# Final norm and residual of the feed-forward phase: splitting the four late tiles into column halves, with new statistics rows, scratch and separate stores

A Trainium2 kernel in raw Bass, reviewed for correctness before it was run.

## The reference

~~~python
import math
import jax, jax.numpy as jnp
from jax import lax
import numpy as np
D_MODEL = 1024
BATCH = 1
SEQ = 1024
DEPTH = 1
DEC_BATCH = 8
DEC_SEQ = 8
PAST_LEN = 8192
PAGE_SIZE = 128
HEAD_DIM = 64
N_RET_HEADS = 8
N_ATT_HEADS = 8
RET_WIDTH = N_RET_HEADS * HEAD_DIM
ATT_WIDTH = N_ATT_HEADS * HEAD_DIM
MIX_WIDTH = RET_WIDTH + ATT_WIDTH
W_IN_COLS = 4 * RET_WIDTH + 3 * ATT_WIDTH
RET_CHUNK = 128
DIL_PATTERNS = ((128, 1), (512, 4), (2048, 16))
MAX_WINDOW = 2048
ATT_BLOCK = 128
N_BUCKETS = 32
MAX_DISTANCE = 2048
ROPE_BASE = 10000.0
D_FF = -(-8 * D_MODEL // (3 * 256)) * 256
NORM_EPS = 1e-6
GN_EPS = 1e-5
kernel_name = 'hymba_retention_dilated_swa_decoder_step'
def rmsnorm(x, g):
    xf = x.astype(jnp.float32)
    y = xf * lax.rsqrt(jnp.mean(xf * xf, axis=-1, keepdims=True) + NORM_EPS) * g.astype(jnp.float32)
    return y.astype(x.dtype)
def rope(x, pos):
    half = HEAD_DIM // 2
    inv = ROPE_BASE ** (-jnp.arange(0, HEAD_DIM, 2, dtype=jnp.float32) / HEAD_DIM)
    ang = pos.astype(jnp.float32)[:, None] * inv[None, :]
    cos = jnp.cos(ang)[None, :, None, :]
    sin = jnp.sin(ang)[None, :, None, :]
    xf = x.astype(jnp.float32)
    x1, x2 = xf[..., :half], xf[..., half:]
    return jnp.concatenate([x1 * cos - x2 * sin, x2 * cos + x1 * sin], axis=-1).astype(x.dtype)
def t5_bucket(dist):
    max_exact = N_BUCKETS // 2
    d_f = jnp.maximum(dist, 1).astype(jnp.float32)
    large = max_exact + (jnp.log(d_f / max_exact) / math.log(MAX_DISTANCE / max_exact)
                         * (N_BUCKETS - max_exact)).astype(jnp.int32)
    large = jnp.minimum(large, N_BUCKETS - 1)
    return jnp.where(dist < max_exact, dist, large)
def pattern_bias(rel_bias, dil, nk):
    dist = jnp.arange(nk + 1, dtype=jnp.int32) * dil
    return rel_bias[t5_bucket(dist)].astype(jnp.float32)
def retention_log_decay():
    return jnp.log1p(-jnp.exp2(-5.0 - jnp.arange(N_RET_HEADS, dtype=jnp.float32)))
def retention_chunk(S, q, k, v, log_g):
    C = q.shape[1]
    q, k, v = q.astype(jnp.float32), k.astype(jnp.float32), v.astype(jnp.float32)
    i = jnp.arange(C, dtype=jnp.float32)
    rel = i[:, None] - i[None, :]
    decay = jnp.where(rel[None] >= 0, jnp.exp(jnp.maximum(rel, 0.0)[None] * log_g[:, None, None]), 0.0)
    inner = jnp.einsum('bihd,bjhd->bhij', q, k) * decay[None]
    cross_decay = jnp.exp((i + 1.0)[:, None] * log_g[None, :])
    o = (jnp.einsum('bhij,bjhe->bihe', inner, v)
         + jnp.einsum('bihd,bhde->bihe', q, S) * cross_decay[None, :, :, None])
    k_decay = jnp.exp((C - 1.0 - i)[:, None] * log_g[None, :])
    S_new = (S * jnp.exp(C * log_g)[None, :, None, None]
             + jnp.einsum('bjhd,bjhe,jh->bhde', k, v, k_decay))
    return S_new, o
def retention_prompt(q, k, v, log_g):
    B, T, H, D = q.shape
    C = min(RET_CHUNK, T)
    nc = T // C
    to_chunks = lambda t: jnp.moveaxis(t.reshape(B, nc, C, H, D), 1, 0)
    S0 = jnp.zeros((B, H, D, D), jnp.float32)
    def step(S, inp):
        qc, kc, vc = inp
        return retention_chunk(S, qc, kc, vc, log_g)
    S_fin, outs = lax.scan(step, S0, (to_chunks(q), to_chunks(k), to_chunks(v)))
    return S_fin, jnp.moveaxis(outs, 0, 1).reshape(B, T, H, D)
def dilated_prompt_stats(q, k, v, bias_k, dil, nk):
    B, S, H, D = q.shape
    Ls = S // dil
    nb = -(-Ls // ATT_BLOCK)
    Lp = nb * ATT_BLOCK
    def sub(t):
        t = t.reshape(B, Ls, dil, H, D).transpose(0, 2, 1, 3, 4).reshape(B * dil, Ls, H, D)
        t = jnp.pad(t, ((0, 0), (0, Lp - Ls), (0, 0), (0, 0)))
        return t.reshape(B * dil, nb, ATT_BLOCK, H, D)
    def band(t):
        prev = jnp.pad(t, ((0, 0), (1, 0), (0, 0), (0, 0), (0, 0)))[:, :-1]
        return jnp.concatenate([prev, t], axis=2)
    qs = sub(q).astype(jnp.float32)
    kb = band(sub(k)).astype(jnp.float32)
    vb = band(sub(v)).astype(jnp.float32)
    qi = jnp.arange(ATT_BLOCK)[:, None]
    kj = jnp.arange(2 * ATT_BLOCK)[None, :]
    dist = ATT_BLOCK + qi - kj
    valid = (dist >= 0) & (dist <= nk)
    valid = valid[None] & ((jnp.arange(nb)[:, None, None] > 0) | (kj[None] >= ATT_BLOCK))
    bias = bias_k[jnp.minimum(jnp.maximum(dist, 0), nk)].transpose(2, 0, 1)
    s = jnp.einsum('bnqhd,bnkhd->bnhqk', qs, kb) + bias
    s = jnp.where(valid[None, :, None], s, -jnp.inf)
    m = jnp.max(s, axis=-1)
    p = jnp.exp(s - m[..., None])
    l = jnp.sum(p, axis=-1)
    acc = jnp.einsum('bnhqk,bnkhd->bnqhd', p, vb)
    def unsub(t):
        rest = t.shape[3:]
        t = t.reshape((B, dil, Lp) + rest)[:, :, :Ls]
        return jnp.swapaxes(t, 1, 2).reshape((B, S) + rest)
    return unsub(jnp.swapaxes(m, 2, 3)), unsub(jnp.swapaxes(l, 2, 3)), unsub(acc)
def dilated_sample_stats(q, k_all, v_all, bias_k, dil, nk, L):
    T = q.shape[1]
    idx = L + jnp.arange(T)[:, None] - jnp.arange(nk + 1)[None, :] * dil
    valid = idx >= 0
    idx_c = jnp.maximum(idx, 0)
    kg = jnp.take(k_all, idx_c, axis=1).astype(jnp.float32)
    vg = jnp.take(v_all, idx_c, axis=1).astype(jnp.float32)
    s = jnp.einsum('bthd,btkhd->bthk', q.astype(jnp.float32), kg) + bias_k.T[None, None]
    s = jnp.where(valid[None, :, None, :], s, -jnp.inf)
    m = jnp.max(s, axis=-1)
    p = jnp.exp(s - m[..., None])
    l = jnp.sum(p, axis=-1)
    acc = jnp.einsum('bthk,btkhd->bthd', p, vg)
    return m, l, acc
def combine_by_denominator(stats):
    m_all = jnp.max(jnp.stack([st[0] for st in stats]), axis=0)
    num = 0.0
    den = 0.0
    for m, l, acc in stats:
        w = jnp.exp(m - m_all)
        num = num + w[..., None] * acc
        den = den + w * l
    return num / den[..., None]
def decoder_layer(x, pos, ret_state, k_buf, v_buf, rel_bias, w_in, g_ret, w_out,
                  g_pre_mix, g_post_mix, g_pre_ffn, g_post_ffn, w_gu, w_down):
    B, T, _ = x.shape
    h = rmsnorm(x, g_pre_mix)
    z = h @ w_in
    R, A = RET_WIDTH, ATT_WIDTH
    rq = z[..., 0:R]
    rk = z[..., R:2 * R]
    rv = z[..., 2 * R:3 * R]
    rg = z[..., 3 * R:4 * R]
    aq = z[..., 4 * R:4 * R + A]
    ak = z[..., 4 * R + A:4 * R + 2 * A]
    av = z[..., 4 * R + 2 * A:4 * R + 3 * A]
    heads = lambda t, n: t.reshape(B, T, n, HEAD_DIM)
    log_g = retention_log_decay()
    rq = rope(heads(rq, N_RET_HEADS), pos)
    rk = rope(heads(rk, N_RET_HEADS), pos) * (HEAD_DIM ** -0.5)
    rv = heads(rv, N_RET_HEADS)
    if ret_state is None:
        S_new, ro = retention_prompt(rq, rk, rv, log_g)
    else:
        S_new, ro = retention_chunk(ret_state.astype(jnp.float32), rq, rk, rv, log_g)
    mu = jnp.mean(ro, axis=-1, keepdims=True)
    var = jnp.mean(jnp.square(ro - mu), axis=-1, keepdims=True)
    ro = (ro - mu) * lax.rsqrt(var + GN_EPS) * g_ret.astype(jnp.float32)[None, None]
    ro = ro.reshape(B, T, RET_WIDTH) * jax.nn.silu(rg.astype(jnp.float32))
    aq = heads(aq, N_ATT_HEADS) * (HEAD_DIM ** -0.5)
    ak = heads(ak, N_ATT_HEADS)
    av = heads(av, N_ATT_HEADS)
    stats = []
    if k_buf is None:
        for win, dil in DIL_PATTERNS:
            nk = win // dil
            stats.append(dilated_prompt_stats(aq, ak, av, pattern_bias(rel_bias, dil, nk), dil, nk))
        L = min(MAX_WINDOW, T)
        k_new, v_new = ak[:, T - L:], av[:, T - L:]
    else:
        L = k_buf.shape[1]
        k_all = jnp.concatenate([k_buf.astype(ak.dtype), ak], axis=1)
        v_all = jnp.concatenate([v_buf.astype(av.dtype), av], axis=1)
        for win, dil in DIL_PATTERNS:
            nk = win // dil
            stats.append(dilated_sample_stats(aq, k_all, v_all, pattern_bias(rel_bias, dil, nk), dil, nk, L))
        k_new, v_new = k_all[:, T:], v_all[:, T:]
    ao = combine_by_denominator(stats).reshape(B, T, ATT_WIDTH)
    mix = jnp.concatenate([ro.astype(x.dtype), ao.astype(x.dtype)], axis=-1) @ w_out
    x = x + rmsnorm(mix, g_post_mix)
    h = rmsnorm(x, g_pre_ffn)
    gu = h @ w_gu
    gate, up = gu[..., :D_FF], gu[..., D_FF:]
    f = (jax.nn.silu(gate) * up) @ w_down
    x = x + rmsnorm(f, g_post_ffn)
    return x, S_new.astype(x.dtype), k_new, v_new
def setup_inputs(seed: int = 0) -> dict:
    key = jax.random.key(seed)
    ks = jax.random.split(key, 20)
    f32 = jnp.float32
    L = min(MAX_WINDOW, PAST_LEN)
    nrm = lambda k, shape, s: jax.random.normal(k, shape, f32) * s
    gain = lambda k, shape: 1.0 + 0.05 * jax.random.normal(k, shape, f32)
    return {
        'x_prompt': nrm(ks[0], (BATCH, SEQ, D_MODEL), 1.0),
        'x_sample': nrm(ks[1], (DEC_BATCH, DEC_SEQ, D_MODEL), 1.0),
        'state_ret': nrm(ks[2], (DEPTH, DEC_BATCH, N_RET_HEADS, HEAD_DIM, HEAD_DIM), 1.0),
        'cache_k_win': nrm(ks[3], (DEPTH, DEC_BATCH, L, N_ATT_HEADS, HEAD_DIM), 1.0),
        'cache_v_win': nrm(ks[4], (DEPTH, DEC_BATCH, L, N_ATT_HEADS, HEAD_DIM), 1.0),
        'rel_bias': nrm(ks[5], (N_BUCKETS, N_ATT_HEADS), 0.5),
        'w_in': nrm(ks[6], (DEPTH, D_MODEL, W_IN_COLS), D_MODEL ** -0.5),
        'g_ret': gain(ks[7], (DEPTH, N_RET_HEADS, HEAD_DIM)),
        'w_out': nrm(ks[8], (DEPTH, MIX_WIDTH, D_MODEL), MIX_WIDTH ** -0.5),
        'g_pre_mix': gain(ks[9], (DEPTH, D_MODEL)),
        'g_post_mix': gain(ks[10], (DEPTH, D_MODEL)),
        'g_pre_ffn': gain(ks[11], (DEPTH, D_MODEL)),
        'g_post_ffn': gain(ks[12], (DEPTH, D_MODEL)),
        'w_gu': nrm(ks[13], (DEPTH, D_MODEL, 2 * D_FF), D_MODEL ** -0.5),
        'w_down': nrm(ks[14], (DEPTH, D_FF, D_MODEL), D_FF ** -0.5),
    }
def reference(x_prompt, x_sample, state_ret, cache_k_win, cache_v_win, rel_bias, w_in, g_ret,
              w_out, g_pre_mix, g_post_mix, g_pre_ffn, g_post_ffn, w_gu, w_down):
    pos_p = jnp.arange(x_prompt.shape[1], dtype=jnp.int32)
    pos_s = PAST_LEN + jnp.arange(x_sample.shape[1], dtype=jnp.int32)
    yp, ys = x_prompt, x_sample
    sp_l, kp_l, vp_l, ss_l, ks_l, vs_l = [], [], [], [], [], []
    for l in range(DEPTH):
        yp, sp, kp, vp = decoder_layer(yp, pos_p, None, None, None, rel_bias, w_in[l], g_ret[l],
                                       w_out[l], g_pre_mix[l], g_post_mix[l], g_pre_ffn[l],
                                       g_post_ffn[l], w_gu[l], w_down[l])
        ys, ss, ksn, vsn = decoder_layer(ys, pos_s, state_ret[l], cache_k_win[l], cache_v_win[l],
                                         rel_bias, w_in[l], g_ret[l], w_out[l], g_pre_mix[l],
                                         g_post_mix[l], g_pre_ffn[l], g_post_ffn[l], w_gu[l], w_down[l])
        sp_l.append(sp); kp_l.append(kp); vp_l.append(vp)
        ss_l.append(ss); ks_l.append(ksn); vs_l.append(vsn)
    return (yp, ys, jnp.stack(sp_l), jnp.stack(kp_l), jnp.stack(vp_l),
            jnp.stack(ss_l), jnp.stack(ks_l), jnp.stack(vs_l))
_drawn_inputs = setup_inputs
def setup_inputs(seed=0):
    import zlib
    import numpy as np
    out = dict(_drawn_inputs(seed))
    spreads = {}
    factors = {}
    for name, (base, spread) in spreads.items():
        noise = np.random.default_rng([zlib.crc32(name.encode()), seed]).standard_normal(out[name].shape)
        drawn = base * np.exp(spread * noise) if base else spread * noise
        out[name] = __import__('jax').numpy.asarray(drawn.astype(out[name].dtype))
    for name, factor in factors.items():
        out[name] = (out[name] * factor).astype(out[name].dtype)
    return out
~~~

## The kernel before

This version passed the check below.

Parts that the change does not touch are left out, as marked.

~~~python
import numpy as np
from contextlib import ExitStack
import concourse.bass as bass
from concourse import mybir
F32 = mybir.dt.float32
F32R = mybir.dt.float32r
ALU = mybir.AluOpType
ACT = mybir.ActivationFunctionType
AXX = mybir.AxisListType.X
D_MODEL, SEQ, DEC_B, DEC_T, PAST = 1024, 1024, 8, 8, 8192
HD, NH, NPAIR = 64, 8, 4
WID = NH * HD
ZC = 7 * WID
L = 2048
D_FF = 2816
NS = DEC_B * DEC_T
NTOK = SEQ + NS
KT = D_MODEL // 128
PT = SEQ // 128
TT = PT + 1
EPS, GN_EPS = 1e-6, 1e-5
NEG = -1e30
N_BUCKETS, MAX_DISTANCE = 32, 2048
WIDE, REST, STILES = 8, 1536, 11
TABW = 1152
TABC = 896 + 127
# ... lines 27 to 88 left out
SHARE = (L - DEC_T) // 60
# ... lines 90 to 96 left out
TAB_ROWS = 128
ORDER = (2, 0, 1, 3, 4, 5, 6)
ROTATED, GATED, SCALED = (1, 2), 3, 4
RING_Z = 4
class RetentionInputs:
    NAMES = (("gain_q", "c_gain_q"), ("gain_k", "c_gain_k"), ("mask", "c_mask"), ("mask_s", "c_mask_s"),
             ("final", "c_final"), ("last_s", "c_last_s"), ("chunk_s", "c_chunk_s"), ("bmask", "c_bmask"))
    def __init__(self, nc, ctx, A):
        sb = lambda n, s: ctx.enter_context(nc.sbuf_tensor(n, s, F32))
# ... lines 106 to 110 left out
        self.landed = [nc.alloc_semaphore(f"zr_landed{t}") for t in range(TT)]
        self.tab_landed = nc.alloc_semaphore("tab_landed")
# ... lines 113 to 121 left out
def in_projection(nc, A, z, h_hi, h_lo, ident, kept, tab_row, tab, ret):
    GROUPS = ZC // WID
    HK = KT // 2
# ... lines 125 to 131 left out
    with ExitStack() as ctx:
        sb = lambda n, s, d=F32: ctx.enter_context(nc.sbuf_tensor(n, s, d))
        ps = lambda n, s: ctx.enter_context(nc.psum_tensor(n, s, F32))
        sem = lambda n: nc.alloc_semaphore("p1_" + n)
# ... lines 136 to 142 left out
        THIRD = TABW // 3
# ... lines 144 to 464 left out
class DistanceTables:
    K, KEYS = N_BUCKETS + 1, STILES * 128
    rows = staticmethod(lambda g: 66 if g == 2 else 99)
    def __init__(self, nc, ctx, A, tab, bias_p, bias_s):
        sb = lambda n, s, d=F32: ctx.enter_context(nc.sbuf_tensor(n, s, d))
        sem = lambda n: nc.alloc_semaphore("p0_" + n)
# ... lines 471 to 475 left out
        self.ps = ctx.enter_context(nc.psum_tensor("table_ps", [128, 512], F32))
# ... lines 477 to 518 left out
def retention(nc, A, z, mix, ident, ret, state_p, tab, bias_p, bias_s, kept_on, stored, sout_ready, ahead):
    with ExitStack() as ctx:
        sb = lambda n, s, d=F32: ctx.enter_context(nc.sbuf_tensor(n, s, d))
        ps = lambda n, s: ctx.enter_context(nc.psum_tensor(n, s, F32))
        sem = lambda n: nc.alloc_semaphore("p2_" + n)
# ... lines 524 to 529 left out
        S = sb("S", [128, 2, NPAIR, 128])
# ... lines 531 to 549 left out
        SAMPLE = PT
# ... lines 551 to 819 left out
def prompt_attention(nc, A, z, mix_t, kept, bias, ident, q_n, k_n, qk_landed, clear, ahead, second_keys, spare, retained, state_s, S_out, sout_ready):
    UNITS, LAST = NPAIR * PT, NPAIR * PT - 1
    RING, PER_PAIR = 3, 28
# ... lines 823 to 833 left out
    with ExitStack() as ctx:
        sb = lambda n, s, d=F32: ctx.enter_context(nc.sbuf_tensor(n, s, d))
        ps = lambda n, s: ctx.enter_context(nc.psum_tensor(n, s, F32))
        sem = lambda n: nc.alloc_semaphore("p3_" + n)
        S, O_T = spare("S3", [128, 2, 2, SEQ]), sb("O_T", [128, 2, SEQ])
# ... lines 839 to 841 left out
        P_T = sb("P_T", [128, 2, 2, PT, 256])
# ... lines 843 to 1075 left out
def sample_attention(nc, A, z, mix_t, bias_s, ident, K, V_first, q_n, K_landed, V_landed, q_landed, out, w_b):
    RING, GROUPS, EARLY_KEYS = 4, 3, 7
    KEYS = STILES * 128
    PER = STILES + GROUPS
# ... lines 1080 to 1090 left out
    with ExitStack() as ctx:
        sb = lambda n, s, d=F32: ctx.enter_context(nc.sbuf_tensor(n, s, d))
        ps = lambda n, s: ctx.enter_context(nc.psum_tensor(n, s, F32))
        sem = lambda n: nc.alloc_semaphore("p4_" + n)
        V = (V_first, sb("V_second", [128, STILES, WID]))
        KT = sb("KT", [128, 2, NPAIR, KEYS])
        Q = sb("Q", [128, NPAIR, DEC_B, 32])
        E, P_T = sb("E4", [128, KEYS]), sb("P_T4", [128, STILES, 128])
        least, total, share = (sb(n, [128, DEC_B]) for n in ("least4", "total4", "share4"))
        O, O_T = sb("O4", [128, 128]), sb("O_T4", [128, NPAIR, NS])
# ... lines 1101 to 1289 left out
BASE = 17024
PIECE = 4 * D_MODEL
HELD = KT // 2
class Layout:
    W_A = BASE
    M_IN = W_A + 2 * HELD * PIECE
    W_B = M_IN + 4 * PIECE
    M_SPLIT = W_B + 2 * HELD * PIECE
    LATE = M_SPLIT + 4 * PIECE
    SMALL = LATE + 6 * PIECE
    SLOTS_HIGH = 143328
    H = SLOTS_HIGH + 4 * PIECE
    BLOCK, SUM = PIECE // 2, 4 * 4 * 384
    RAW, SLOTS_LOW = W_A, W_A + 4 * PIECE
    S1, T_D = M_IN, M_IN + 2 * SUM
    SILU = W_B
    F = SILU + 4 * 2 * NTOK
    HELD_SUMS = F + 4 * 2 * NTOK
    F_S = HELD_SUMS + 3 * 4 * 384
    S4 = F_S + 1024
    RAW_D = S4 + 2 * SUM
    T_GU = RAW_D + 2 * PIECE
    STAT = T_GU + 2 * BLOCK
    S2, S3 = LATE, LATE + 2 * SUM
    T_LAST = SMALL + 640
    SPARE = H
    G_POST, SQUARES, Y_SAMPLE, X_ROWS = W_B, W_B + PIECE, W_B + 2 * PIECE, W_B + 3 * PIECE
    Y_LATE, Y_EARLY = M_IN, LATE
    RAW_LAST = LATE + 4 * PIECE
CHUNKS = ((0, 384), (384, 384), (768, 320))
# ... lines 1320 to 1333 left out
class OutInputs:
    def __init__(self, nc, A, mix, mix_t):
# ... lines 1336 to 1345 left out
        self.w_landed = [nc.alloc_semaphore(f"w_landed{i}") for i in range(HELD)]
        self.m_landed, self.x_landed = ([nc.alloc_semaphore(f"{n}{i}") for i in range(2)] for n in ("m_landed", "ox_landed"))
        self.split_hi, self.split_lo = nc.alloc_semaphore("split_hi"), nc.alloc_semaphore("split_lo")
# ... lines 1349 to 1368 left out
class OutProjection:
    def __init__(self, nc, ctx, A, x_mid, h, ident, kept, inputs, w_b):
        at = lambda n, s, o, d=F32: nc.alloc_sbuf_tensor_at(n, s, d, offset=o)
        ps = lambda n, s: ctx.enter_context(nc.psum_tensor(n, s, F32))
        sem = lambda n: nc.alloc_semaphore("p5_" + n)
# ... lines 1374 to 1393 left out
    HK = KT // 2
# ... lines 1395 to 1531 left out
    def gain(self, dve, t):
        for q in range(2):
# ... lines 1534 to 1536 left out
            dve.tensor_tensor(self.hg[:, q], self.x_ps[q][:, :, :],
                              spread(self.gT[:, self.HK * q:self.HK * q + self.HK], [128, self.HK, 128]),
                              ALU.mult).then_inc(self.hg_ready, 1)
    def tensor(self, pe):
        def turn_mix(t):
# ... lines 1542 to 1554 left out
        def project(t):
            pe.wait_ge(self.m_lo_ready, t + 1)
            if t >= 2:
                pe.wait_ge(self.y_ready, t - 1)
            for c in range(0, D_MODEL, 512):
                for k in range(KT):
# ... lines 1561 to 1596 left out
PRODUCTS = 7
P1, P2, P6, P7, P5, P4, P3 = range(PRODUCTS)
class Count:
    GROUPS = D_FF // 256
    RING, FIRST, PER = 8, 8, 20
    END = FIRST + PER * (GROUPS - 1)
    SUMMED_AT = 4
    CLOSES = (1, 3, 4, 5, 6, 7, 8, 10)
    CHAINS = 2 * (GROUPS - 1)
# ... lines 1606 to 1627 left out
    @classmethod
    def ended(cls, pair):
        return cls.stepped(cls.GROUPS * P3 - 1) + pair + 1
    @classmethod
# ... lines 1632 to 1643 left out
def out_and_ffn(nc, A, z, x_mid, h, f_d, wt_d, ident, kept, inputs, w_b):
    HK, SUB, GROUPS = KT // 2, 2, Count.GROUPS
    LAST, RING, LEAD = GROUPS - 1, Count.RING, 6
    LATE_PAIRS = 2
    STEPS = GROUPS * P3
    PACED = [(24 + 5 * n // 3, 24 + 5 * (n + 1) // 3) for n in range(Count.CHAINS - 2)]
    EARLY_TILES, LATE_TILES = (3, 4, 5, 7), (0, 1, 2, 6)
    FINAL = (PT, 3, 4, 0, 5, 1, 7, 2, 6)
# ... lines 1652 to 1655 left out
    with ExitStack() as ctx:
        at = lambda n, s, o, d=F32: nc.alloc_sbuf_tensor_at(n, s, d, offset=o)
        ps = lambda n, s: ctx.enter_context(nc.psum_tensor(n, s, F32))
        out = OutProjection(nc, ctx, A, x_mid, h, ident, kept, inputs, w_b)
        sem = lambda n: nc.alloc_semaphore("p6_" + n)
# ... lines 1661 to 1679 left out
        last_places = [Layout.H + i * PIECE for i in range(17)] + [Layout.S4 + i * PIECE for i in range(5)]
        last_hi = [at(f"last_hi{i}", [128, 512], o, F32R) for i, o in enumerate(last_places)]
        last_lo = [at(f"last_lo{i}", [128, 512], o + Layout.BLOCK, F32R) for i, o in enumerate(last_places)]
        raw_last = [at(f"raw_last{i}", [128, 2, 512], Layout.RAW_LAST + i * PIECE) for i in range(2)]
        y = {t: at(f"y{t}", [128, D_MODEL], Layout.Y_LATE + i * PIECE) for i, t in enumerate(EARLY_TILES)}
        y |= {t: at(f"y{t}", [128, D_MODEL], Layout.Y_EARLY + i * PIECE) for i, t in enumerate(LATE_TILES)}
        y[PT] = at("y_s", [128, D_MODEL], Layout.Y_SAMPLE)
        g_post, squares = at("g_post6", [128, D_MODEL], Layout.G_POST), at("squares6", [128, D_MODEL], Layout.SQUARES)
        x_m = [at(f"x_m{i}", [128, D_MODEL], Layout.X_ROWS + i * PIECE) for i in range(2)]
        stat, mhalf = at("stat6", [128, 3, TT], Layout.STAT), at("mhalf6", [128, 1], Layout.STAT + 128)
        gate_ps, up_ps = ([out.y_ps[1 - i][:, c:c + 512] for i in range(2)] for c in (0, 512))
        chain_a, chain_b, rest_ps = gate_ps[0], up_ps[0], (gate_ps[1], up_ps[1])
        flat = lambda bank: bank.rearrange("p k n -> p (k n)")
        sample_ps = (flat(out.m_ps), flat(ps("d_ps", [128, 4, 128])))
        pair_a = (flat(out.x_ps[0]), flat(out.x_ps[1]), gate_ps[1], gate_ps[0])
        pair_b = (up_ps[0], up_ps[1], *sample_ps)
        raw_landed, step_landed = [sem(f"raw_landed{i}") for i in range(2)], [sem(f"step_landed{i}") for i in range(4)]
        last_landed, x_landed = [sem(f"last_landed{i}") for i in range(2)], [sem(f"x_landed{i}") for i in range(2)]
        (first_landed, down_landed, g_landed, f_stored, f_sum_stored, t_stored, y_stored) = map(
            sem, ("first_landed", "down_landed", "g_landed", "f_stored", "f_sum_stored", "t_stored", "y_stored"))
        (half_set, s2_formed, s_formed, s3_formed, s_hi_ready, s3_hi_ready, s_ready, s3_ready) = map(
            sem, ("half_set", "s2_formed", "s_formed", "s3_formed", "s_hi_ready", "s3_hi_ready", "s_ready", "s3_ready"))
        (hi_ready, lo_ready, t_ready, done, held_ready, silu_ready, c_ready, f_ready, f_s_hi, f_s_ready, f_sum_ready,
         t_down_ready) = map(sem, ("hi_ready", "lo_ready", "t_ready", "done", "held_ready", "silu_ready", "c_ready", "f_ready",
                                   "f_s_hi", "f_s_ready", "f_sum_ready", "t_down_ready"))
        (sample_low, folded, y_copied, y_added, last_hi_ready, last_lo_ready, squared, mean_ready, rstd_ready, scaled,
         y_ready) = map(sem, ("sample_low", "folded", "y_copied", "y_added", "last_hi_ready", "last_lo_ready", "squared",
                              "mean_ready", "rstd_ready", "scaled", "y_ready"))
        first_rows = {k: (h.hi[k], h.lo[k]) for k in h.hi}
        moving = {P1: first_rows[0, 0], P2: first_rows[1, 0], P4: first_rows[1, 1], P6: (s_hi[1], s_lo[1]),
                  P7: (s_hi[2], s_lo[2]), P5: (s_hi[0], s_lo[0]), P3: (s_hi[3], s_lo[3])}
        blocks_of = lambda t: t[:, :].rearrange("p (k n) -> p k n", k=HK)
        part_of = lambda hh, q, sub: raw[hh][:, HK * q:HK * q + HK, 128 * sub:128 * sub + 128]
        f_cols = {0: ((0, 384, 0),), 1: ((512, 384, 0),), 2: ((384, 128, 0), (896, 192, 128))}
        c_cols = lambda c: slice(CHUNKS[c][0], CHUNKS[c][0] + CHUNKS[c][1])
        early, late = slice(512, 1024), slice(0, 512)
        def gate_up_source(g, hh, i):
            return (part_of(hh, 0, 0), part_of(hh, 1, 0), t2[:, :, :], part_of(hh, 0, 1), t3[:, :, :], part_of(hh, 0, 0),
# ... lines 1718 to 1736 left out
        with nc.Block() as block:
            @block.sync
            def _(sp):
# ... lines 1740 to 1769 left out
                def load_operands(p, g, dst, landed):
# ... lines 1771 to 1778 left out
                    else:
                        sp.wait_ge(t_stored, 64 * g + 64)
                        sp.dma_start(dst[:, 1, :], wt_d[{P7: 0, P6: 1, P4: 2, P5: 3}[p], g]).then_inc(landed, 16)
                def load_step(s):
                    if s < 4:
# ... lines 1784 to 1787 left out
                def load_last(g):
                    if g >= 2:
                        sp.wait_ge(last_lo_ready, 2 * g - 2)
                    else:
                        sp.wait_ge(done, made(LAST, 1, 10))
                    load_operands(P3, g, raw_last[g % 2], last_landed[g % 2])
                def load_x(i):
                    t = FINAL[i]
                    if i >= 2:
                        sp.wait_ge(y_ready, i - 1)
                    sp.dma_start(x_m[i % 2][at_rows(t), :], x_mid[t * 128:t * 128 + tile_rows(t), :]).then_inc(x_landed[i % 2], 16)
                out.sync(sp, load_first)
                for hh in range(2):
# ... lines 1801 to 1833 left out
                sp.wait_ge(c_ready, 3 * Count.CHAINS)
                sp.dma_start(g_post[:, :], A["g_post_ffn"][0].partition_broadcast(128)).then_inc(g_landed, 16)
                load_x(0)
                load_x(1)
                for s in range(8, STEPS):
                    load_step(s)
                    if s >= GROUPS * P5 + 4 and s % 2 == 0:
                        load_last((s - GROUPS * P5 - 4) // 2)
                load_last(LAST - 1)
                load_last(LAST)
                for i, t in enumerate(FINAL):
                    sp.wait_ge(y_ready, i + 1)
                    to = (A["y_prompt"][0, t * 128:t * 128 + 128, :] if t < PT
                          else A["y_sample"].rearrange("b t d -> (b t) d"))
                    sp.dma_start(to, y[t][at_rows(t), :]).then_inc(y_stored, 16)
                    if i + 2 < TT:
                        load_x(i + 2)
                sp.wait_ge(y_stored, 16 * TT)
            @block.gpsimd
            def _(pool):
                def copies(n, m):
                    for i in range(n, m):
                        copy_windows(pool, A, kept, i * SHARE, SHARE)
                def root(i):
                    t = FINAL[i]
                    pool.wait_ge(mean_ready, i + 1)
                    pool.tensor_tensor(stat[:, 2, t:t + 1], stat[:, 1, t:t + 1], mhalf[:, :], ALU.pow).then_inc(rstd_ready, 1)
                out.gpsimd(pool)
                pool.memset(mhalf[:, :], -0.5).then_inc(half_set, 1)
                pool.memset(stat[:, :, :], 1.0).then_inc(half_set, 1)
                out.low(pool, PT)
# ... lines 1865 to 1871 left out
                for g in range(1, LAST):
                    for hh in range(2):
                        pool.wait_ge(done, made(g, hh, 1))
                        copies(*PACED[2 * g - 2 + hh])
                pool.wait_ge(half_set, 2)
                root(0)
                for p in range(6):
                    pool.wait_ge(done, stepped(GROUPS * p + 7 if p < 4 else GROUPS * p - 3))
                    copies(54 + p, 55 + p)
                for i in range(1, TT):
# ... lines 1882 to 1884 left out
            def _(act):
                def split(n):
                    if n >= RING:
                        act.wait_ge(done, Count.used(n - RING))
                    if n < Count.FIRST:
                        if n < 4:
# ... lines 1891 to 1914 left out
                def unit(u):
                    sub, c = divmod(u, 3)
                    n = CHUNKS[c][1]
                    act.wait_ge(done, u + 1)
                    act.activation(silu[:, sub, c_cols(c)], gate_ps[u % 2][:, 0:n], ACT.Silu).then_inc(silu_ready, 1)
                def sample_high(g, sub):
                    act.wait_ge(f_ready, 6 * g + ((3, 6) if g == 0 else (2, 5))[sub])
                    if g:
                        act.wait_ge(done, summed(g - 1, 3))
                    act.copy(f_s[:, sub, 0:NS], f[:, sub, SEQ:NTOK]).then_inc(f_s_hi, 1)
                def hold(g, hh, k):
                    c = Count.chain(g, hh)
                    act.wait_ge(done, made(g, hh, (0, 4, 6)[k]))
                    if c:
                        act.wait_ge(c_ready, 3 * c - 3 + (1, 3, 2)[k])
# ... lines 1930 to 1934 left out
                def silu_of_bank(g, j, product, bank, sub, chunk):
                    act.wait_ge(done, made(g, 0, product))
                    act.wait_ge(f_ready, 6 * g)
                    act.activation(silu[:, sub, c_cols(chunk)], bank[:, 0:CHUNKS[chunk][1]], ACT.Silu).then_inc(silu_ready, 1)
                def copy_pairs(product, first, tiles, cols):
                    for i in range(4):
                        act.wait_ge(done, stepped(GROUPS * product + LAST, i))
                        act.copy(y[tiles[i]][:, cols], pair_a[i]).then_inc(y_copied, 1)
                def split_last(m):
                    g = m // 2
                    act.wait_ge(last_landed[g % 2], 32 * (g // 2) + 32)
                    if m == 0:
                        act.wait_ge(f_sum_stored, 64 * GROUPS)
                        act.wait_ge(t_stored, 64 * GROUPS)
                        act.wait_ge(lo_ready, down(LAST, 3) + 1)
                    act.copy(last_hi[m][:, :], raw_last[g % 2][:, m % 2, :]).then_inc(last_hi_ready, 1)
                def square(i):
                    t = FINAL[i]
                    if t == PT:
                        act.wait_ge(folded, 2)
                    elif t in EARLY_TILES:
                        act.wait_ge(y_copied, 13 + EARLY_TILES.index(t))
                        act.wait_ge(y_added, 5 + EARLY_TILES.index(t))
                    else:
                        act.wait_ge(y_added, 9 + LATE_TILES.index(t))
                    if i:
                        act.wait_ge(squared, i)
                    rows = at_rows(t)
                    act.activation(squares[rows, :], y[t][rows, :], ACT.Square, accum_out=stat[rows, 0, t:t + 1]).then_inc(squared, 1)
                out.scalar(act, lambda eng, p: (split(2 * p), split(2 * p + 1)))
                act.wait_ge(half_set, 2)
                unit(0)
                out.high(act, PT)
                for n in range(4, 8):
                    split(n)
                unit(1)
                unit(2)
# ... lines 1972 to 2021 left out
                for s in range(STEPS):
                    if s == Count.SUMMED_AT:
                        for m in range(4):
                            split_ahead(down(LAST, m) + LEAD)
                        act.wait_ge(done, summed(LAST, 3))
                        act.wait_ge(f_stored, 48 * GROUPS)
                        act.wait_ge(f_sum_ready, 4 * GROUPS)
# ... lines 2029 to 2034 left out
                    if s == STEPS - 1:
                        split_last(2 * GROUPS - 2)
                        split_last(2 * GROUPS - 1)
                    if s == 8:
                        square(0)
                    if s == GROUPS * P1 + LAST:
                        copy_pairs(P1, 0, LATE_TILES, slice(0, 512))
                    if s == GROUPS * P6 + LAST:
                        copy_pairs(P6, 4, LATE_TILES, slice(512, 1024))
                    if s == GROUPS * P7 + LAST:
                        act.wait_ge(t_stored, 64 * GROUPS)
                        copy_pairs(P7, 8, EARLY_TILES, slice(512, 1024))
                    if s == GROUPS * P4 + LAST:
                        copy_pairs(P4, 12, EARLY_TILES, slice(0, 512))
                for i in range(1, TT):
                    square(i)
            @block.vector
            def _(dve):
                def low(n):
# ... lines 2054 to 2070 left out
                def add_gate(g, k, product, sub, chunk):
                    dve.wait_ge(done, made(g, 0, product))
                    dve.wait_ge(held_ready, 3 * Count.chain(g, 0) + (1, 3, 2)[k])
                    dve.tensor_tensor(silu[:, sub, c_cols(chunk)], chain_b[:, 0:384], held[:, (0, 2, 1)[k], :], ALU.add).then_inc(c_ready, 1)
                def add_up(g, k, product, j, sub, chunk):
                    to = slice(f_cols[chunk][0][0], f_cols[chunk][0][0] + 384)
                    c = Count.chain(g, 1)
                    dve.wait_ge(done, made(g, 1, product))
                    dve.wait_ge(held_ready, 3 * c + (1, 3, 2)[k])
                    dve.tensor_tensor(f[:, sub, to], chain_b[:, 0:384], held[:, (0, 2, 1)[k], :], ALU.add).then_inc(c_ready, 1)
                    dve.wait_ge(c_ready, 3 * c + k + 1)
                    dve.wait_ge(silu_ready, 6 * g + j + 1)
                    dve.tensor_tensor(f[:, sub, to], f[:, sub, to], silu[:, sub, c_cols(chunk)], ALU.mult).then_inc(f_ready, 1)
                def third(g, hh):
                    c = Count.chain(g, hh)
# ... lines 2086 to 2089 left out
                    dve.wait_ge(t_ready, 4 * c + 1)
                    dve.tensor_tensor(t2[:, :, :], t3[:, :, :], part_of(hh, 0, 0), ALU.add).then_inc(t_ready, 1)
                def fourth(g, hh):
                    c = Count.chain(g, hh)
# ... lines 2094 to 2099 left out
                def sums_of_f(g):
# ... lines 2101 to 2103 left out
                    else:
                        dve.wait_ge(s_ready, 3)
                        dve.wait_ge(s3_formed, 3)
                    dve.tensor_tensor(f_sums[0][:, :], f[:, 0, early], f[:, 1, early], ALU.add).then_inc(f_sum_ready, 1)
                    dve.wait_ge(f_sum_ready, 4 * g + 1)
                    dve.tensor_tensor(f_sums[1][:, :], f_sums[0][:, :], f[:, 0, late], ALU.subtract).then_inc(f_sum_ready, 1)
                    dve.wait_ge(f_sum_ready, 4 * g + 2)
                    dve.tensor_tensor(f_sums[2][:, :], f[:, 1, late], f_sums[1][:, :], ALU.subtract).then_inc(f_sum_ready, 1)
                    dve.tensor_tensor(f_sums[3][:, :], f[:, 0, late], f[:, 0, early], ALU.subtract).then_inc(f_sum_ready, 1)
                def differences_of_down(g):
                    dve.wait_ge(down_landed, 16 * g + 16)
# ... lines 2115 to 2118 left out
                    dve.wait_ge(t_down_ready, 4 * g + 1)
                    dve.tensor_tensor(t_down[1][:, :], t_down[0][:, :], raw_d[:, 0, left], ALU.add).then_inc(t_down_ready, 1)
                    dve.wait_ge(t_down_ready, 4 * g + 2)
                    dve.tensor_tensor(t_down[2][:, :], raw_d[:, 1, left], t_down[1][:, :], ALU.subtract).then_inc(t_down_ready, 1)
                    dve.tensor_tensor(t_down[3][:, :], raw_d[:, 0, right], raw_d[:, 0, left], ALU.subtract).then_inc(t_down_ready, 1)
                def add_pairs(product, first, tiles, copied):
                    for i in range(4):
                        dve.wait_ge(done, stepped(GROUPS * product + LAST, i))
                        dve.wait_ge(y_copied, copied + i + 1)
                        cols = slice(0, 512) if product == P2 else slice(512, 1024)
                        dve.tensor_tensor(y[tiles[i]][:, cols], y[tiles[i]][:, cols], pair_b[i], ALU.add).then_inc(y_added, 1)
                def low_last(m):
                    dve.wait_ge(last_hi_ready, m + 1)
                    dve.tensor_tensor(last_lo[m][:, :], raw_last[m // 2 % 2][:, m % 2, :], last_hi[m][:, :].bitcast(F32),
                                      ALU.subtract).then_inc(last_lo_ready, 1)
                def finish(i):
                    t = FINAL[i]
                    rows = at_rows(t)
                    dve.wait_ge(squared, i + 1)
                    dve.tensor_scalar(stat[rows, 1, t:t + 1], stat[rows, 0, t:t + 1], 1.0 / D_MODEL, EPS,
                                      ALU.mult, ALU.add).then_inc(mean_ready, 1)
                    dve.wait_ge(rstd_ready, i + 1)
                    dve.scalar_tensor_tensor(y[t][rows, :], y[t][rows, :], stat[rows, 2, t:t + 1], g_post[rows, :],
                                             ALU.mult, ALU.mult).then_inc(scaled, 1)
                    dve.wait_ge(scaled, i + 1)
                    dve.wait_ge(x_landed[i % 2], 16 * (i // 2) + 16)
                    dve.tensor_tensor(y[t][rows, :], y[t][rows, :], x_m[i % 2][rows, :], ALU.add).then_inc(y_ready, 1)
                def difference_of_rows():
                    hi, lo = ((part[0, 0][:, :, :].bitcast(F32), part[0, 1][:, :, :].bitcast(F32)) for part in (h.hi, h.lo))
                    dve.tensor_tensor(s_sum[2][:, :, :], *hi, ALU.subtract).then_inc(s3_formed, 1)
                    dve.tensor_tensor(s_rest[2][:, :, :], *lo, ALU.subtract).then_inc(s3_formed, 1)
                    dve.wait_ge(s3_formed, 2)
                    dve.tensor_tensor(s_sum[2][:, :, :], s_sum[2][:, :, :], s_rest[2][:, :, :], ALU.add).then_inc(s3_formed, 1)
                def low_of_difference():
                    dve.wait_ge(s3_hi_ready, 1)
                    dve.tensor_tensor(s_lo[2][:, :, :], s_sum[2][:, :, :], s_hi[2][:, :, :].bitcast(F32), ALU.subtract).then_inc(s3_ready, 1)
                def sums_of_rows():
                    (a21, a22), (a21_lo, a22_lo) = ((part[0, 1][:, :, :].bitcast(F32), part[1, 1][:, :, :].bitcast(F32)) for part in (h.hi, h.lo))
                    dve.tensor_tensor(s_sum[0][:, :, :], a21, a22, ALU.add).then_inc(s2_formed, 1)
                    dve.tensor_tensor(s_rest[0][:, :, :], a21_lo, a22_lo, ALU.add).then_inc(s2_formed, 1)
                    dve.wait_ge(s2_formed, 2)
                    dve.tensor_tensor(s_sum[0][:, :, :], s_sum[0][:, :, :], s_rest[0][:, :, :], ALU.add).then_inc(s2_formed, 1)
                def less_first_rows():
                    a11, a11_lo = (part[0, 0][:, :, :].bitcast(F32) for part in (h.hi, h.lo))
# ... lines 2163 to 2166 left out
                def second_rows_less():
# ... lines 2168 to 2170 left out
                    dve.wait_ge(s2_formed, 5)
                    dve.tensor_tensor(s_sum[3][:, :, :], s_rest[3][:, :, :], a12_lo, ALU.add).then_inc(s_formed, 1)
                def low_of_sum(n, i):
                    dve.wait_ge(s_hi_ready, n + 1)
# ... lines 2175 to 2204 left out
                for g in range(1, GROUPS):
# ... lines 2206 to 2221 left out
                    for i in range(8):
                        low_ahead(gate_up(g, 1, i) + LEAD)
                        if i == 1:
                            dve.wait_ge(f_stored, 48 * g)
                            dve.wait_ge(f_sum_ready, 4 * g)
                            add_up(g, 0, 2, 0, 0, 0)
                            dve.wait_ge(done, made(g, 1, 3))
                            times(g, 1, rest_ps[0], 0, 2)
                        if i == 2 and g < LAST:
# ... lines 2231 to 2238 left out
                        if i == 6:
                            dve.wait_ge(done, made(g, 1, 8))
                            times(g, 3, chain_a, 0, 1)
                        if i == 7:
                            dve.wait_ge(done, made(g, 1, 9))
                            times(g, 4, rest_ps[1], 1, 2)
                            add_up(g, 2, 10, 5, 1, 0)
                    sample_low_part(g, 1)
                for s in range(STEPS):
                    if s == 2:
                        sums_of_f(LAST)
                    if s == Count.SUMMED_AT:
                        for m in range(4):
                            low_ahead(down(LAST, m) + LEAD)
                        for c in range(2):
                            cols = slice(512 * c, 512 * c + 512)
                            dve.wait_ge(sample_low, c + 1)
                            dve.tensor_tensor(y[PT][0:NS, cols], sample_ps[c][0:NS, :], y[PT][0:NS, cols], ALU.add).then_inc(folded, 1)
                    low_ahead(Count.step(s) + LEAD)
                    low_ahead(Count.step(s) + 1 + LEAD)
                    if s >= GROUPS * P5 + 2:
                        low_last(s - GROUPS * P5 - 2)
                    if s == STEPS - 1:
                        low_last(2 * GROUPS - 2)
                        low_last(2 * GROUPS - 1)
                    if s == 9:
                        dve.wait_ge(half_set, 2)
                        dve.wait_ge(g_landed, 16)
                        finish(0)
                    if s == GROUPS * P2 + LAST:
                        add_pairs(P2, 0, LATE_TILES, 0)
                    if s == GROUPS * P5 + LAST:
                        add_pairs(P5, 4, EARLY_TILES, 8)
                finish(1)
                finish(2)
                for i in range(4):
                    t = LATE_TILES[i]
                    dve.wait_ge(done, ended(i))
                    dve.wait_ge(y_copied, 4 + i + 1)
                    dve.tensor_tensor(y[t][:, early], y[t][:, early], pair_b[i], ALU.add).then_inc(y_added, 1)
                    finish(FINAL.index(t))
                    if i < 2:
                        finish(FINAL.index(EARLY_TILES[2 + i]))
            @block.tensor
            def _(pe):
                def first_unit(u):
                    sub, c = divmod(u, 3)
                    n = CHUNKS[c][1]
                    if u >= 2:
                        pe.wait_ge(f_ready, u - 1)
                    else:
                        pe.wait_ge(out.y_ready, PT + u)
                    out.rows_ready(pe, min(3 * u + 2, PT))
                    for hh, bank in enumerate((gate_ps, up_ps)):
                        if (u, hh) == (1, 1):
                            out.turn(pe, PT)
                        for k in range(KT):
# ... lines 2296 to 2298 left out
                            for m, (w, x) in enumerate(((w_hi, x_hi), (w_hi, x_lo), (w_lo, x_hi))):
                                mm = pe.matmul(bank[u % 2][:, 0:n], w, x, start=(k, m) == (0, 0), stop=(k, m) == (KT - 1, 2))
                    mm.then_inc(done, 1)
                def product(n, bank, x, fresh):
                    x_hi, x_lo = x
                    cols = x_hi.shape[2]
                    for k in range(HK):
                        w_hi, w_lo = (s[n % RING][:, 128 * k:128 * k + 128] for s in (slot_hi, slot_lo))
                        for m, (w, v) in enumerate(((w_hi, x_hi), (w_hi, x_lo), (w_lo, x_hi))):
                            mm = pe.matmul(bank[:, 0:cols], w, v[:, k, :], start=fresh and (k, m) == (0, 0),
                                           stop=(k, m) == (HK - 1, 2), skip_group_check=True)
                    mm.then_inc(done, 1)
                def sample_products(g):
                    pe.wait_ge(f_s_ready, 2 * g + 2)
                    for m in range(4):
# ... lines 2314 to 2316 left out
                        for e, w in enumerate((slot_hi, slot_lo)):
                            mm = pe.matmul(sample_ps[c], f_s[:, sub, :], w[n % RING][:, :], start=(g, sub, e) == (0, 0, 0),
                                           stop=(g, sub, e) == (LAST, 1, 1), skip_group_check=True)
                        mm.then_inc(done, 1)
                def chain(g, hh):
                    c = Count.chain(g, hh)
# ... lines 2323 to 2367 left out
                def pair_free(p, i):
# ... lines 2369 to 2374 left out
                    elif p == P6:
                        pe.wait_ge(y_copied, i + 1)
                    elif p == P7:
                        pe.wait_ge(y_copied, 4 + i + 1)
                    elif p == P5:
                        pe.wait_ge(y_added, i + 1)
                    elif p == P4:
                        pe.wait_ge(y_copied, 8 + i + 1)
                    elif p == P3:
                        pe.wait_ge(y_added, 4 + i + 1)
                def pair_products(bank, i, f_hi, f_lo, w_hi, w_lo, fresh, ends):
                    own = slice(128 * i, 128 * i + 128)
# ... lines 2387 to 2389 left out
                def step(s):
# ... lines 2391 to 2394 left out
                    for i in range(4):
# ... lines 2396 to 2399 left out
                        if g == LAST or i == 3:
                            mm.then_inc(done, 1)
                def last_product(i):
                    pair_free(P3, i)
                    for g in range(GROUPS):
                        if i == 0:
                            pe.wait_ge(last_lo_ready, 2 * g + 2)
                        mm = pair_products(pair_b[i], i, last_hi[2 * g], last_lo[2 * g], last_hi[2 * g + 1], last_lo[2 * g + 1],
                                           False, g == LAST)
                    mm.then_inc(done, 1)
                out.tensor(pe)
                for u in range(6):
# ... lines 2412 to 2423 left out
OUTPUTS = {
# ... lines 2425 to 2428 left out
def hymba_layer(nc, A):
    scratch = lambda n, s: nc.dram_tensor(n, s, F32, kind="Internal").ap()
# ... lines 2431 to 2436 left out
    kept = nc.alloc_semaphore("kept")
    with nc.sbuf_tensor("ident", [128, 128], F32) as ident, ExitStack() as for_retention:
# ... lines 2439 to 2441 left out
        with nc.cleanup_on_exit():
            with nc.sbuf_tensor("h_hi", [128, KT, SEQ + 2 * NS], F32R) as h_hi, \
                 nc.sbuf_tensor("h_lo", [128, KT, SEQ], F32R) as h_lo:
                in_projection(nc, A, z, h_hi, h_lo, ident, kept, tab_row, tab, ret)
        sems = lambda name, n: [nc.alloc_semaphore(f"{name}{i}") for i in range(n)]
        qk_landed, padded = nc.alloc_semaphore("qk_landed"), nc.alloc_semaphore("padded")
        K_landed, V_landed = sems("K_landed", 2), sems("V_landed", 2)
        q_landed = nc.alloc_semaphore("q_landed")
        with_2_3, with_2_4, with_3_4 = ExitStack(), ExitStack(), ExitStack()
        hold = lambda life, side, name, shape, dtype=F32: life.enter_context(nc.sbuf_tensor(name, shape, dtype, side=side))
# ... lines 2452 to 2456 left out
        sout_ready = nc.alloc_semaphore("sout_ready")
        retained = [nc.alloc_semaphore(n) for n in ("mix_stored0", "mix_stored1", "state_stored")]
# ... lines 2459 to 2461 left out
        K, V = hold(with_3_4, "right", "K", [128, 2, STILES, WID]), hold(with_3_4, "right", "V_first", [128, STILES, WID])
# ... lines 2463 to 2479 left out
        with nc.sbuf_tensor("out_inputs", [128, (Layout.W_B - Layout.W_A) // 4], F32):
# ... lines 2481 to 2484 left out
def kernel(**inputs):
# ... lines 2486 to 2490 left out
    A = {n: nc.dram_tensor(n, a.shape, mybir.dt.from_np(a.dtype), kind="ExternalInput").ap() for n, a in arrays.items()}
    for n, shape in OUTPUTS.items():
        A[n] = nc.dram_tensor(n, shape, F32, kind="ExternalOutput").ap()
# ... lines 2494 to 2497 left out
~~~

## The change

The four tiles of `LATE_TILES` get their columns 0–511 well before columns 512–1023, which wait for the last product. The change squares the finished half and multiplies it by the gain during the P6 steps. After the last product only the other half still needs squaring and scaling. The two sums of squares are then merged, each half is finished by one fused multiply-add with the residual row, and each half is stored as soon as it is ready.

~~~diff
--- before.py
+++ after.py
@@ -1685,9 +1685,10 @@
         y |= {t: at(f"y{t}", [128, D_MODEL], Layout.Y_EARLY + i * PIECE) for i, t in enumerate(LATE_TILES)}
         y[PT] = at("y_s", [128, D_MODEL], Layout.Y_SAMPLE)
         g_post, squares = at("g_post6", [128, D_MODEL], Layout.G_POST), at("squares6", [128, D_MODEL], Layout.SQUARES)
         x_m = [at(f"x_m{i}", [128, D_MODEL], Layout.X_ROWS + i * PIECE) for i in range(2)]
-        stat, mhalf = at("stat6", [128, 3, TT], Layout.STAT), at("mhalf6", [128, 1], Layout.STAT + 128)
+        stat, mhalf = at("stat6", [128, 5, TT], Layout.STAT), at("mhalf6", [128, 1], Layout.STAT + 512)
+        scaled_late = [at(f"scaled_late{j}", [128, 512], Layout.RAW + j * Layout.BLOCK) for j in range(4)]
         gate_ps, up_ps = ([out.y_ps[1 - i][:, c:c + 512] for i in range(2)] for c in (0, 512))
         chain_a, chain_b, rest_ps = gate_ps[0], up_ps[0], (gate_ps[1], up_ps[1])
         flat = lambda bank: bank.rearrange("p k n -> p (k n)")
         sample_ps = (flat(out.m_ps), flat(ps("d_ps", [128, 4, 128])))
@@ -1704,8 +1705,9 @@
                                    "f_s_hi", "f_s_ready", "f_sum_ready", "t_down_ready"))
         (sample_low, folded, y_copied, y_added, last_hi_ready, last_lo_ready, squared, mean_ready, rstd_ready, scaled,
          y_ready) = map(sem, ("sample_low", "folded", "y_copied", "y_added", "last_hi_ready", "last_lo_ready", "squared",
                               "mean_ready", "rstd_ready", "scaled", "y_ready"))
+        left_squared, left_scaled, late_scaled, left_ready = map(sem, ("left_squared", "left_scaled", "late_scaled", "left_ready"))
         first_rows = {k: (h.hi[k], h.lo[k]) for k in h.hi}
         moving = {P1: first_rows[0, 0], P2: first_rows[1, 0], P4: first_rows[1, 1], P6: (s_hi[1], s_lo[1]),
                   P7: (s_hi[2], s_lo[2]), P5: (s_hi[0], s_lo[0]), P3: (s_hi[3], s_lo[3])}
         blocks_of = lambda t: t[:, :].rearrange("p (k n) -> p k n", k=HK)
@@ -1841,15 +1843,23 @@
                         load_last((s - GROUPS * P5 - 4) // 2)
                 load_last(LAST - 1)
                 load_last(LAST)
                 for i, t in enumerate(FINAL):
+                    if t in LATE_TILES:
+                        sp.wait_ge(left_ready, LATE_TILES.index(t) + 1)
+                        sp.dma_start(A["y_prompt"][0, t * 128:t * 128 + 128, late], y[t][:, late]).then_inc(y_stored, 16)
+                        sp.wait_ge(y_ready, i + 1)
+                        sp.dma_start(A["y_prompt"][0, t * 128:t * 128 + 128, early], y[t][:, early]).then_inc(y_stored, 16)
+                        if i + 2 < TT:
+                            load_x(i + 2)
+                        continue
                     sp.wait_ge(y_ready, i + 1)
                     to = (A["y_prompt"][0, t * 128:t * 128 + 128, :] if t < PT
                           else A["y_sample"].rearrange("b t d -> (b t) d"))
                     sp.dma_start(to, y[t][at_rows(t), :]).then_inc(y_stored, 16)
                     if i + 2 < TT:
                         load_x(i + 2)
-                sp.wait_ge(y_stored, 16 * TT)
+                sp.wait_ge(y_stored, 16 * (TT + 4))
             @block.gpsimd
             def _(pool):
                 def copies(n, m):
                     for i in range(n, m):
@@ -1947,8 +1957,15 @@
                         act.wait_ge(f_sum_stored, 64 * GROUPS)
                         act.wait_ge(t_stored, 64 * GROUPS)
                         act.wait_ge(lo_ready, down(LAST, 3) + 1)
                     act.copy(last_hi[m][:, :], raw_last[g % 2][:, m % 2, :]).then_inc(last_hi_ready, 1)
+                def left_square(j):
+                    t = LATE_TILES[j]
+                    act.wait_ge(y_added, j + 1)
+                    act.wait_ge(squared, 1)
+                    if j:
+                        act.wait_ge(left_squared, j)
+                    act.activation(squares[:, late], y[t][:, late], ACT.Square, accum_out=stat[:, 3, t:t + 1]).then_inc(left_squared, 1)
                 def square(i):
                     t = FINAL[i]
                     if t == PT:
                         act.wait_ge(folded, 2)
@@ -1956,10 +1973,14 @@
                         act.wait_ge(y_copied, 13 + EARLY_TILES.index(t))
                         act.wait_ge(y_added, 5 + EARLY_TILES.index(t))
                     else:
                         act.wait_ge(y_added, 9 + LATE_TILES.index(t))
+                        act.wait_ge(squared, i)
+                        act.activation(squares[:, early], y[t][:, early], ACT.Square, accum_out=stat[:, 0, t:t + 1]).then_inc(squared, 1)
+                        return
                     if i:
                         act.wait_ge(squared, i)
+                        act.wait_ge(left_squared, 4)
                     rows = at_rows(t)
                     act.activation(squares[rows, :], y[t][rows, :], ACT.Square, accum_out=stat[rows, 0, t:t + 1]).then_inc(squared, 1)
                 out.scalar(act, lambda eng, p: (split(2 * p), split(2 * p + 1)))
                 act.wait_ge(half_set, 2)
@@ -2040,8 +2061,11 @@
                     if s == GROUPS * P1 + LAST:
                         copy_pairs(P1, 0, LATE_TILES, slice(0, 512))
                     if s == GROUPS * P6 + LAST:
                         copy_pairs(P6, 4, LATE_TILES, slice(512, 1024))
+                    if s == GROUPS * P6 + 6:
+                        for j in range(4):
+                            left_square(j)
                     if s == GROUPS * P7 + LAST:
                         act.wait_ge(t_stored, 64 * GROUPS)
                         copy_pairs(P7, 8, EARLY_TILES, slice(512, 1024))
                     if s == GROUPS * P4 + LAST:
@@ -2130,8 +2154,33 @@
                 def low_last(m):
                     dve.wait_ge(last_hi_ready, m + 1)
                     dve.tensor_tensor(last_lo[m][:, :], raw_last[m // 2 % 2][:, m % 2, :], last_hi[m][:, :].bitcast(F32),
                                       ALU.subtract).then_inc(last_lo_ready, 1)
+                def left_scale(j):
+                    t = LATE_TILES[j]
+                    dve.wait_ge(left_squared, j + 1)
+                    dve.tensor_scalar(stat[:, 4, t:t + 1], stat[:, 3, t:t + 1], 1.0 / D_MODEL, EPS, ALU.mult, ALU.add).then_inc(left_scaled, 1)
+                    dve.tensor_tensor(y[t][:, late], y[t][:, late], g_post[:, late], ALU.mult).then_inc(left_scaled, 1)
+                def complete(j):
+                    t = LATE_TILES[j]
+                    dve.wait_ge(done, ended(j))
+                    dve.wait_ge(y_copied, 4 + j + 1)
+                    dve.tensor_tensor(y[t][:, early], y[t][:, early], pair_b[j], ALU.add).then_inc(y_added, 1)
+                    dve.wait_ge(y_added, 9 + j)
+                    dve.tensor_tensor(scaled_late[j][:, :], y[t][:, early], g_post[:, early], ALU.mult).then_inc(late_scaled, 1)
+                def finish_halves(j):
+                    t, i = LATE_TILES[j], FINAL.index(LATE_TILES[j])
+                    dve.wait_ge(squared, i + 1)
+                    dve.wait_ge(left_scaled, 2 * j + 2)
+                    dve.scalar_tensor_tensor(stat[:, 1, t:t + 1], stat[:, 0, t:t + 1], 1.0 / D_MODEL, stat[:, 4, t:t + 1],
+                                             ALU.mult, ALU.add).then_inc(mean_ready, 1)
+                    dve.wait_ge(rstd_ready, i + 1)
+                    dve.wait_ge(x_landed[i % 2], 16 * (i // 2) + 16)
+                    dve.scalar_tensor_tensor(y[t][:, late], y[t][:, late], stat[:, 2, t:t + 1], x_m[i % 2][:, late],
+                                             ALU.mult, ALU.add).then_inc(left_ready, 1)
+                    dve.wait_ge(late_scaled, j + 1)
+                    dve.scalar_tensor_tensor(y[t][:, early], scaled_late[j][:, :], stat[:, 2, t:t + 1], x_m[i % 2][:, early],
+                                             ALU.mult, ALU.add).then_inc(y_ready, 1)
                 def finish(i):
                     t = FINAL[i]
                     rows = at_rows(t)
                     dve.wait_ge(squared, i + 1)
@@ -2139,9 +2188,9 @@
                                       ALU.mult, ALU.add).then_inc(mean_ready, 1)
                     dve.wait_ge(rstd_ready, i + 1)
                     dve.scalar_tensor_tensor(y[t][rows, :], y[t][rows, :], stat[rows, 2, t:t + 1], g_post[rows, :],
                                              ALU.mult, ALU.mult).then_inc(scaled, 1)
-                    dve.wait_ge(scaled, i + 1)
+                    dve.wait_ge(scaled, 1 + (PT, *EARLY_TILES).index(t))
                     dve.wait_ge(x_landed[i % 2], 16 * (i // 2) + 16)
                     dve.tensor_tensor(y[t][rows, :], y[t][rows, :], x_m[i % 2][rows, :], ALU.add).then_inc(y_ready, 1)
                 def difference_of_rows():
                     hi, lo = ((part[0, 0][:, :, :].bitcast(F32), part[0, 1][:, :, :].bitcast(F32)) for part in (h.hi, h.lo))
@@ -2266,20 +2315,25 @@
                         dve.wait_ge(g_landed, 16)
                         finish(0)
                     if s == GROUPS * P2 + LAST:
                         add_pairs(P2, 0, LATE_TILES, 0)
+                    if s == GROUPS * P6 + 8:
+                        for j in range(4):
+                            left_scale(j)
                     if s == GROUPS * P5 + LAST:
                         add_pairs(P5, 4, EARLY_TILES, 8)
                 finish(1)
                 finish(2)
-                for i in range(4):
-                    t = LATE_TILES[i]
-                    dve.wait_ge(done, ended(i))
-                    dve.wait_ge(y_copied, 4 + i + 1)
-                    dve.tensor_tensor(y[t][:, early], y[t][:, early], pair_b[i], ALU.add).then_inc(y_added, 1)
-                    finish(FINAL.index(t))
-                    if i < 2:
-                        finish(FINAL.index(EARLY_TILES[2 + i]))
+                complete(0)
+                finish_halves(0)
+                finish(FINAL.index(EARLY_TILES[2]))
+                complete(1)
+                finish_halves(1)
+                finish(FINAL.index(EARLY_TILES[3]))
+                complete(2)
+                finish_halves(2)
+                complete(3)
+                finish_halves(3)
             @block.tensor
             def _(pe):
                 def first_unit(u):
                     sub, c = divmod(u, 3)
~~~

## The check

The check is the build for the chip, then a run in the instruction-level simulator with its race detector on. The run must end, and the outputs must be finite and agree with the reference within bounds. The ways it can end:

A. it passes
B. a data race: two accesses to the same memory (SBUF, PSUM or DRAM) that nothing orders, a PSUM bank conflict among them
C. a semaphore race: a wait that different increments can meet, or an increment or clear that is not ordered with a wait and can change what the wait sees
D. deadlock or hang: instructions wait on each other for ever, whether the build finds the cycle, the simulator stops, or the run times out
E. NaN or inf turns up in an output or on the way
F. wrong values: finite, but they differ from the reference by more than the check allows
G. a read of memory that was never written or still holds another tile's data, or an access out of bounds
H. the build refuses the kernel: no space, an operand or instruction that the hardware rules do not allow, or a check of the builder such as low-precision accumulation
I. the chip stops the program with an error

## The review, before the run

**Scratch placement (most risk).** `scaled_late[j]` lies at `Layout.RAW + j * Layout.BLOCK`, bytes 17024 to 25216.
- `SLOTS_LOW` begins at 33408, so only the raw staging area is hit. The step buffers probably lie there too: four `step_landed` semaphores fit four pieces of 4096 bytes, though that allocation is not shown.
- If so, steps 64 and 65 are the last users of the two pieces overwritten.
- The first write is in `complete(0)`, after VectorE's whole `STEPS` loop and `dve.wait_ge(done, ended(j))`. Each VectorE low part should follow ScalarE's high part, which follows the landed DMA. The P3 products run after every step's products. All earlier accesses are therefore ordered.
- P3 operands are elsewhere: `last_hi`/`last_lo` at `H` and `S4`, `raw_last` at `LATE + 4 * PIECE`.

**Statistics.** `stat` is 5·9·4 = 180 bytes from 113792, and `mhalf` moves to 114304. `LATE` begins at 115328 and `T_GU` ends at 113792, so nothing overlaps. Both stay in the `M_SPLIT` piece they used before, behind the same Pool memsets. ScalarE waits `half_set` at its start, and VectorE does so at step 9.

**Left half of the late tiles.**
- The P2 add at step 21 gives `y_added` 1–4. `left_square(j)` at step 28 waits `j + 1`, plus `squared` 1 for the shared `squares` buffer.
- `left_scale(j)` at step 30 waits `left_squared` `j + 1` before multiplying `y[t][:, late]` in place. `g_landed` was awaited at step 9.
- The P6 copy at step 32 writes only columns 512–1023.
- - No cycle: ScalarE has issued its splits past step 28 before blocking on step 21's add, and VectorE's `left_scale` at step 30 itself waits only for ScalarE's step 28.

**Right half.**
- `complete(j)` increments `y_added` to 8 + j + 1 = 9 + j, which is exactly its own wait and ScalarE's wait in `square`.
- ScalarE squares `y[t][:, early]` while VectorE only reads it. VectorE overwrites it after `squared` reaches `i + 1`.
- `scaled_late` is read after `late_scaled` `j + 1`.

**Order of tiles.** `FINAL` is 8, 3, 4, 0, 5, 1, 7, 2, 6. VectorE runs indices 0, 1, 2, 3, 4, 5, 6, 7, 8, so `mean_ready` and `rstd_ready` still count `i + 1`. `scaled` now rises only for 8, 3, 4, 5, 7. The new wait `1 + (PT, *EARLY_TILES).index(t)` gives 1 to 5, matching it.

**Same-engine reads.** `left_scaled` has two increments per tile, and `2 * j + 2` covers both `stat[:, 4, t]` and the scaled half.

**Squares buffer.** Full-width squares of early tiles wait `squared` i and `left_squared` 4. Right-half squares wait `squared` i.

**Stores and residual rows.**
- SP waits `left_ready` 1 to 4 in the order 0, 1, 2, 6, the same order as VectorE. While the left half is being stored, VectorE writes only disjoint columns.
- `load_x(i + 2)` follows `y_ready` `i + 1`, which comes after both reads of `x_m[i % 2]`. For i = 3 the row needs `x_landed[1]` at 32, met by `load_x(3)`, issued at i = 1.
- There are 9 + 4 = 13 stores, and the last wait is `16 * (TT + 4)`.

**PSUM.** `complete(j)` reads the same `pair_b[j]` bank after the same `ended(j)` as the old code. No new bank access appears.

**Numerics.** left/D + EPS + right/D equals the full mean plus EPS. y·g·rstd + x differs from the old order only in rounding. All four late tiles have 128 rows, so no partial-row read appears.

**Operands.** The new three-operand calls start at partition 0 with fp32 operands. One uses the immediate `1.0 / D_MODEL`, which is an ordinary scalar form.

**Resources.** Four more semaphores are allocated. The Trainium skill's overview gives 256 per NeuronCore, and the full count is not visible here.

**Least trust:** the reuse of `RAW`, because the step buffers' allocation is hidden. The semaphore budget is second.

Chances: A 88%, B 4%, C 1%, D 2%, E 0.5%, F 1.5%, G 1%, H 2%, I 0%.

Forecast: A.

## The result

The version passed the check. It also gave the right result on a Trainium2 chip.

## Why

**New scratch over old staging.** `scaled_late` takes bytes 17024 to 25216, the start of `Layout.RAW`. It ends below `SLOTS_LOW` at 33408, so no weight slot is touched. Its only writer is `complete(j)`, which stands after VectorE's loop over `STEPS` and behind `dve.wait_ge(done, ended(j))`. `ended` counts past every step's products in TensorE's order, so operands staged there for the steps are already spent. The buffers that fill `RAW` during the steps are in lines left out, so that link is inferred, but the race detector was on and raised nothing. Each tile has its own 2048 bytes. Writing them inside the steps, as `left_scale` does with its own data, would probably have met live staging (not run).

**Statistics.** The larger `stat` needs 5·9·4 = 180 bytes per partition. The old `mhalf` lay only 128 bytes past `Layout.STAT`, so leaving it there would have put it inside `stat`. At `Layout.STAT + 512` it is clear, and `LATE` starts only at 115328.

**Count of `scaled`.** Late tiles no longer increment `scaled`. VectorE's order over `FINAL` is still 0 to 8, but only tiles 8, 3, 4, 5 and 7 raise it. With the old wait, `finish(4)` would ask for 5 when its own increment brings the count to 4, and VectorE would stop for ever (not run). `1 + (PT, *EARLY_TILES).index(t)` asks for 4 there. `mean_ready`, `rstd_ready`, `squared` and `y_ready` still rise once per entry of `FINAL`, so their `i + 1` waits stand.

**Left half.** The names mislead: `late` is columns 0 to 511, the half that is complete first. It is final after `add_pairs(P2, 0, LATE_TILES, 0)` at step 21. `left_square(j)` waits `act.wait_ge(y_added, j + 1)`, and `left_scale(j)` rewrites the half in place only after `dve.wait_ge(left_squared, j + 1)`. That second wait also covers VectorE's own earlier add, through ScalarE's wait. Swapping the two slices would have squared columns that the P6 copy fills at step 32 and P3 completes after the loop (not run).

**No circular wait.** In code order, ScalarE's `left_square` stands at step 28 and needs VectorE's add of step 21. VectorE's `left_scale` stands at step 30 and needs ScalarE's step 28. Each wait points backwards. After the loop, `complete(j)` stands before `finish_halves(j)`, so the `y_added` count of 9 + j that `square` awaits comes before VectorE waits on `squared`.

**Right half.** `complete(j)` waits `y_added` 9 + j, its own increment, before it multiplies. `finish_halves` overwrites `y[t][:, early]` only after `squared` at `i + 1` (ScalarE's read) and `late_scaled` at `j + 1` (VectorE's read).

**Shared `squares`.** `square(0)` precedes the left squares through `act.wait_ge(squared, 1)`, and the left squares precede the later ones through `act.wait_ge(left_squared, 4)`.

**Stores and residual rows.** SP takes `left_ready` and then `y_ready` before `load_x(i + 2)`, so both reads of `x_m[i % 2]` are over before it is refilled. Thirteen stores match `16 * (TT + 4)`. The old `16 * TT` would have let SP finish with 64 increments, four stores' worth, still to come (not run).

**Numerics.** Left sum over D plus `EPS`, plus right sum over D, is the old mean plus `EPS`. The new order of multiplication changes rounding only, and both runs agree with the reference.

Not settled: whether the change saves time, since no timing is shown, and how close the semaphore total is to its limit.

## On a chip

The chip run gave the right result, but a correct output does not exclude a rare timing hazard. The Trainium skill, page "VectorE: DVE Perf Modes", says back-to-back VectorE instructions can read stale data without a semaphore; in the code printed, the new same-engine hand-offs wait directly (`y_added`, `left_scaled`, `late_scaled`) or through another engine's semaphore (`left_squared`).

## The review in hindsight

The forecast was right. The deciding steps were the recount of `scaled`, which "now rises only for 8, 3, 4, 5, 7", set against the new wait, and the placing of the left half's cross-engine waits at their step numbers (21, 28, 30). Each closed one way to hang.

The byte sums for `stat`, `mhalf` and `scaled_late` closed the overlaps as far as the printed layout allows. The place of least trust, the reuse of `RAW`, was named with its missing link stated. The semaphore budget, left open there, is settled as far as the build goes, since the kernel built.

One thing was passed over: the review did not say why VectorE may touch the left half without waiting on `y_added` itself. ScalarE's wait carries that order.

## What to carry to other kernels

When some items leave a shared loop for a path of their own, recount every semaphore the loop raised once per item: a wait of `i + 1` counts on one increment from each item up to `i`. When a small tensor grows at a fixed offset, redo the byte sum against its neighbour. When finished scratch is reused, find the wait that comes after its last reader. When one store becomes two, add the extra increments to the final wait and refill a shared input only after both halves have read it.
